# A change to a kernel

A Trainium2 kernel in Tile for eight cores. Each change is traced through the code before it is run; then its result is given, and at the end why.

## The inputs

From the reference program:

~~~python
D_MODEL = 1024
BATCH = 1
SEQ = 256
DEPTH = 2
D_MIX = D_MODEL
D_MLSTM = D_MIX // 2
D_SB = D_MIX - D_MLSTM
H_MLSTM = 4
DH_MLSTM = D_MLSTM // H_MLSTM
H_SB = 8
DH_SB = D_SB // H_SB
CONV_K = 4
MLSTM_CHUNK = 64
SB_BLOCK = 128
P_IN = 4 * D_MLSTM + 2 * H_MLSTM + 3 * D_SB
D_FF_DENSE = 2752
N_EXPERTS = 8
TOP_K = 2
D_FF_EXPERT = 3584
N_DENSE_LAYERS = (DEPTH + 1) // 2
N_MOE_LAYERS = DEPTH // 2
EPS = 1e-6
M_INIT = -1e30
kernel_name = 'hybrid_mlstm_stickbreak_moe'
_drawn_inputs = setup_float32
def setup_float32(seed: int = 0) -> dict:
    key = jax.random.key(0)
    ks = jax.random.split(key, 20)
    f32 = jnp.float32
    nrm = lambda k, shape, fan_in: jax.random.normal(k, shape, f32) * (fan_in ** -0.5)
    return {
        'x': jax.random.normal(ks[0], (BATCH, SEQ, D_MODEL), f32),
        'norm_mix_g': 1.0 + 0.02 * jax.random.normal(ks[1], (DEPTH, D_MODEL), f32),
        'w_in': nrm(ks[2], (DEPTH, D_MODEL, P_IN), D_MODEL),
        'b_igate': 0.1 * jax.random.normal(ks[3], (DEPTH, H_MLSTM), f32),
        'b_fgate': 3.0 + 3.0 * jax.random.uniform(ks[4], (DEPTH, H_MLSTM), f32),
        'conv_w': nrm(ks[5], (DEPTH, CONV_K, 2 * D_MLSTM), CONV_K),
        'conv_b': 0.02 * jax.random.normal(ks[6], (DEPTH, 2 * D_MLSTM), f32),
        'g_mlstm': 1.0 + 0.02 * jax.random.normal(ks[7], (DEPTH, D_MLSTM), f32),
        'g_sb': 1.0 + 0.02 * jax.random.normal(ks[8], (DEPTH, D_SB), f32),
        'w_out': nrm(ks[9], (DEPTH, D_MIX, D_MODEL), D_MIX),
        'norm_ffn_g': 1.0 + 0.02 * jax.random.normal(ks[10], (DEPTH, D_MODEL), f32),
        'ffn_w_gate': nrm(ks[11], (N_DENSE_LAYERS, D_MODEL, D_FF_DENSE), D_MODEL),
        'ffn_w_up': nrm(ks[12], (N_DENSE_LAYERS, D_MODEL, D_FF_DENSE), D_MODEL),
        'ffn_w_down': nrm(ks[13], (N_DENSE_LAYERS, D_FF_DENSE, D_MODEL), D_FF_DENSE),
        'w_router': nrm(ks[14], (N_MOE_LAYERS, D_MODEL, N_EXPERTS), D_MODEL),
        'moe_w_gate': nrm(ks[15], (N_MOE_LAYERS, N_EXPERTS, D_MODEL, D_FF_EXPERT), D_MODEL),
        'moe_w_up': nrm(ks[16], (N_MOE_LAYERS, N_EXPERTS, D_MODEL, D_FF_EXPERT), D_MODEL),
        'moe_w_down': nrm(ks[17], (N_MOE_LAYERS, N_EXPERTS, D_FF_EXPERT, D_MODEL), D_FF_EXPERT),
        'norm_final_g': 1.0 + 0.02 * jax.random.normal(ks[18], (D_MODEL,), f32),
    }
def setup_float32(seed=0):
    import zlib
    import numpy as np
    out = dict(_drawn_inputs(seed))
    spreads = {}
    factors = {'b_igate': 38.205,
     'conv_b': 3.439,
     'g_mlstm': 2.902,
     'norm_final_g': 8.381,
     'g_sb': 3.972,
     'norm_ffn_g': 3.289}
    for name, (base, spread) in spreads.items():
        noise = np.random.default_rng([zlib.crc32(name.encode()), seed]).standard_normal(out[name].shape)
        drawn = base * np.exp(spread * noise) if base else spread * noise
        out[name] = __import__('jax').numpy.asarray(drawn.astype(out[name].dtype))
    for name, factor in factors.items():
        out[name] = (out[name] * factor).astype(out[name].dtype)
    return out
def setup_inputs():
    return {k: jnp.asarray(v).astype(jnp.bfloat16) for k, v in setup_float32(0).items()}
~~~

## The kernel

This version passes the check below.

~~~python
import math
from concourse import bass, mybir
from concourse.masks import make_identity
from concourse.kernels.custom_comms.mesh import tile_mesh_allgather_device, tile_mesh_alltoall_device
G = [list(range(8))]
C3 = ("core_a", "core_b", "hbm")
AF = mybir.ActivationFunctionType
ALU = mybir.AluOpType
BF = mybir.dt.bfloat16
F32 = mybir.dt.float32
EPS = 1e-6
SILU = "silu_and_others"
LNEXP = "natural_log_exp_and_others"
NEG = -1e30
NW = 704
FFT = [(0, 128), (128, 128), (256, 88)]
SLOTS = 128
MINW = 104
def input_shard_spec():
    return {
        "w_out": (None, None, C3),
        "ffn_w_gate": (None, None, C3),
        "ffn_w_up": (None, None, C3),
        "ffn_w_down": (None, C3, None),
        "moe_w_gate": (None, C3, None, None),
        "moe_w_up": (None, C3, None, None),
        "moe_w_down": (None, C3, None, None),
    }
def kernel(tc, ins, outs):
    nc = tc.nc
    V, S, PE, GP = nc.vector, nc.scalar, nc.tensor, nc.gpsimd
    out = outs[0]
    pools = [
        tc.sbuf_pool(name="persist", bufs=1),
        tc.sbuf_pool(name="work", bufs=1),
        tc.psum_pool(name="psum", bufs=1),
    ]
    P, W, PSP = [p.__enter__() for p in pools]
    def ps(shape=(128, 512), dt=F32, tag="ps", bufs=4):
        return PSP.tile(list(shape), dt, name="ps", tag=tag, bufs=bufs)
    cnt = [0]
    def wt(shape, dt, name, bufs=1):
        return W.tile(list(shape), dt, name=name, tag=name, bufs=bufs)
    def allgather(o, i, pat="R p f -> S p R f"):
        tile_mesh_allgather_device(tc, o, i, pat, replica_groups=G)
    manual = tc.manual_schedule(engines={mybir.EngineType.PE, mybir.EngineType.Activation, mybir.EngineType.DVE})
    manual.__enter__()
    def gather2(*items):
        with tc.collective(replica_groups=G, shared_outs=[o for o, _, _ in items], sems=len(items)) as cc:
            for sem, (o, i, pat) in zip(cc.sems, items):
                cc.remote_dma_broadcast_einops(o, i, remote_sem=sem, repeat=pat)
            for sem, (o, i, pat) in zip(cc.sems, items):
                cc.wait_inc(sem, 16, acquire=[o])
    def gate(d, g, why="pace"):
        tc.add_manual_dep(
            d.ins, g.ins.name, mybir.DependencyInfo(mybir.DependencyClass.Sync, mybir.DependencyReason.DATA), reason=why
        )
    epsc = P.tile([128, 1], F32, name="epsc")
    V.memset(epsc[:], EPS)
    lneps = P.tile([128, 1], F32, name="lneps")
    V.memset(lneps[:], math.log(EPS))
    def rsq(o, i, eps=True):
        if eps:
            S.activation(o, i, AF.Ln, bias=epsc[0 : o.shape[0], :])
        else:
            S.activation(o, i, AF.Ln)
        return S.activation(o, o, AF.Exp, scale=-0.5)
    def tt(o, a, b, op):
        V.tensor_tensor(o, a, b, op)
    spid = nc.sync.partition_id()
    vpid = nc.vector.partition_id()
    wide = P.tile([128, 256], BF, name="wide")
    V.memset(wide[:], 0.0)
    iden = P.tile([128, 128], BF, name="iden")
    make_identity(nc, iden[:])
    blk = [None] * 7
    NB = 4
    NEXT = [0]
    def load_next(n, after=None):
        for _ in range(n):
            b, w, a = NEXT[0] // 6, NEXT[0] // 2 % 3, NEXT[0] % 2
            NEXT[0] += 1
            c = slice(512 * b, 512 * b + 512)
            if a == 0:
                if w == 0:
                    blk[b] = []
                shape = [128, 8, 512] if w < 2 else [128, 4, 1024]
                blk[b].append(P.tile(shape, BF, name="mw", tag=("mg", "mu", "md")[w], bufs=NB))
            t = blk[b][w]
            if w < 2:
                src = ins[("moe_w_gate", "moe_w_up")[w]][0, 0, :, c].rearrange("(k p) n -> p k n", p=128)
            else:
                src = ins["moe_w_down"][0, 0, c, :].rearrange("(k p) n -> p k n", p=128)
            h = t.shape[1] // 2
            d = nc.sync.dma_start(out=t[:, a * h : a * h + h], in_=src[:, a * h : a * h + h])
            if after is not None:
                gate(d, after)
    L0cm = tc.sbuf_pool(name="l0", bufs=1, side="right")
    L0 = L0cm.__enter__()
    def load_win(wi, l, eng, pid, after=None, part=None):
        w = ins["w_in"]
        def col(off, n):
            return w[l, :, bass.ds(off, n)].rearrange("(k p) n -> p k n", p=128)
        m = pid // 2
        def one(dst, off, n):
            d = eng.dma_start(out=wi[:, :, dst : dst + n], in_=col(off, n))
            if after is not None:
                gate(d, after)
        if part == 0:
            one(448, pid * 64 + 2056, 64)
            one(512, pid * 64 + 2568, 64)
            one(640, pid * 64 + 1536, 64)
            one(0, m * 128, 128)
            one(128, m * 128 + 512, 128)
            return
        if part is None:
            load_win(wi, l, eng, pid, after, 0)
        one(384, pid * 64 + 3080, 64)
        one(320, pid * 64 + 1024, 64)
        one(256, m * 256 - pid * 64 + 1088, 64)
    nc.scalar.preload_act_table_set(LNEXP)
    ifg = P.tile([128, 2, 8, 8], BF, name="ifg")
    rows0 = L0.tile([8, 128], BF, name="rows0")
    nc.sync.dma_start(out=rows0[:], in_=ins["norm_mix_g"][0, :].rearrange("(k p) -> k p", p=128))
    xt = L0.tile([128, 2, 1024], BF, name="xt", tag="xt")
    for t in range(2):
        nc.sync.dma_start(out=xt[:, t, :], in_=ins["x"][0, t * 128 : (t + 1) * 128, :])
    for l in range(1):
        nc.sync.dma_start(out=ifg[:, l], in_=ins["w_in"][l, :, 2048:2056].rearrange("(k p) n -> p k n", p=128))
    stat = L0.tile([128, 3, 1024], BF, name="stat", tag="fd")
    cwf, gf = stat[0:8, 0, :], stat[32:34]
    cbf = stat[64:65, 0:2, :].rearrange("o l (j c) -> o l j c", j=2)
    bif = L0.tile([33, 2, 4], BF, name="bif")
    nc.sync.dma_start(out=cwf, in_=ins["conv_w"].rearrange("l t c -> (l t) c"))
    nc.sync.dma_start(out=gf[:, 0, 0:512], in_=ins["g_sb"][:, :])
    nc.sync.dma_start(out=gf[:, 0, 512:1024], in_=ins["g_mlstm"][:, :])
    nc.sync.dma_start(out=gf[:, 1, :], in_=ins["norm_ffn_g"][:, :])
    nc.sync.dma_start(out=gf[:, 2, :], in_=ins["norm_mix_g"][:, :])
    nc.sync.dma_start(out=cbf, in_=ins["conv_b"].rearrange("(o l) (j c) -> o l j c", o=1, j=2))
    nc.sync.dma_start(out=bif[0:1], in_=ins["b_igate"].rearrange("(o l) h -> o l h", o=1))
    nc.sync.dma_start(out=bif[32:33], in_=ins["b_fgate"].rearrange("(o l) h -> o l h", o=1))
    rows = L0.tile([8, 5, 128], BF, name="rows")
    small = P.tile([128, 22], F32, name="small")
    smallb = P.tile([128, 2], F32, name="smallb")
    rowb = P.tile([128, 2, 2, 128], BF, name="rowb")
    GP.memset(rowb[:], 0.0)
    c_cw = [[0, 8], [4, 12]]
    c_g, c_gffn, c_gmix = 16, 18, 20
    wi0 = L0.tile([128, 8, NW], BF, name="wi0")
    wi1 = P.tile([128, 8, NW], BF, name="wi1")
    V.memset(wi0[:, :, 576:640], 0.0)
    GP.memset(wi1[:, :, 576:640], 0.0)
    load_win(wi0, 0, nc.sync, spid, part=0)
    load_win(wi0, 0, nc.sync, spid, part=1)
    for l in range(1, 2):
        nc.sync.dma_start(out=ifg[:, l], in_=ins["w_in"][l, :, 2048:2056].rearrange("(k p) n -> p k n", p=128))
    wrb = P.tile([128, 8], BF, name="wrb")
    nc.sync.dma_start(out=wrb[:], in_=ins["w_router"][0, bass.ds(spid * 128, 128), :])
    def load_gfb(after):
        gfb = M.tile([128, 256], BF, name="gfb")
        for q in range(4):
            d = nc.sync.dma_start(
                out=gfb[32 * q : 32 * q + 32, :],
                in_=ins["norm_final_g"][256 * q : 256 * q + 256].rearrange("(o f) -> o f", o=1).to_broadcast([32, 256]),
            )
            gate(d, after)
        return gfb
    def load_wout(l, pool, after=None):
        t = pool.tile([128, 8, 128], BF, name=f"wo{l}")
        for h in range(2):
            d = nc.sync.dma_start(
                out=t[64 - 64 * h : 128 - 64 * h],
                in_=ins["w_out"][l, 512 * h : 512 * h + 512, :].rearrange("(r p) n -> p r n", p=64),
            )
            if after is not None:
                gate(d, after)
        return t
    wo = [load_wout(0, L0), None]
    fg = L0.tile([128, 8, 344], BF, name="fg")
    fu = L0.tile([128, 8, 344], BF, name="fu")
    fd = L0.tile([128, 3, 1024], BF, name="fd", tag="fd")
    nc.sync.dma_start(out=fg[:], in_=ins["ffn_w_gate"][0].rearrange("(k p) n -> p k n", p=128))
    nc.sync.dma_start(out=fu[:], in_=ins["ffn_w_up"][0].rearrange("(k p) n -> p k n", p=128))
    for i, (o, n) in enumerate(FFT):
        nc.sync.dma_start(out=fd[0:n, i, :], in_=ins["ffn_w_down"][0, o : o + n, :])
    load_next(3)
    def tri(name, dt, fill_in, fill_out, pat, cm, op):
        t = P.tile([128, 128], dt, name=name)
        GP.memset(t[:], fill_in)
        GP.affine_select(out=t[:], in_=t[:], compare_op=op, fill=fill_out, base=0, pattern=[[pat, 128]], channel_multiplier=cm)
        return t
    mask_strict = tri("mask_strict", BF, 0.0, NEG, 1, -1, ALU.is_gt)
    mask_incl = tri("mask_incl", BF, 0.0, NEG, 1, -1, ALU.is_ge)
    tri_neg = tri("tri_neg", F32, -1.0, 0.0, -1, 1, ALU.is_ge)
    neg1 = P.tile([128, 128], F32, name="neg1")
    V.memset(neg1[:], -1.0)
    onef = P.tile([128, 128], F32, name="onef")
    V.memset(onef[:], 1.0)
    inv1k = P.tile([128, 128], F32, name="inv1k")
    V.memset(inv1k[:], 1.0 / 1024)
    oneb = P.tile([128, 256], BF, name="oneb")
    V.memset(oneb[:], 1.0)
    mean_s = P.tile([64, 128], BF, name="mean_s")
    V.memset(mean_s[:, 0:64], 1.0 / 64)
    V.memset(mean_s[:, 64:128], 0.0)
    mean_m = P.tile([128, 128], BF, name="mean_m")
    V.memset(mean_m[:, 0:64], 0.0)
    V.memset(mean_m[:, 64:128], 1.0 / 128)
    half1 = P.tile([128, 128], BF, name="half1")
    V.memset(half1[:], 0.0)
    V.memset(half1[0:1, 64:128], 1.0)
    d2b = P.tile([128, 256], BF, name="d2b")
    LA = P.tile([128, 256], F32, name="LA")
    RB = P.tile([128, 256], F32, name="RB")
    part = P.tile([128, 256], F32, name="part")
    for t in (d2b, LA, RB, part):
        GP.memset(t[:], 0.0)
    GP.memset(LA[32:33, :], -1.0)
    GP.memset(RB[0:1, :], 1.0)
    epsh = P.tile([128, 1], F32, name="epsh")
    V.memset(epsh[0:64], EPS)
    V.memset(epsh[64:128], 0.0)
    lno = P.tile([128, 256], F32, name="lno")
    V.memset(lno[0:64], 0.0)
    tri_pos = iota_i = selb = sel17 = fsum = None
    def late_constants():
        nonlocal tri_pos, iota_i, selb, sel17, fsum
        tri_pos = tri("tri_pos", BF, 1.0, 0.0, 1, -1, ALU.is_gt)
        iota_i = P.tile([128, 128], F32, name="iota_i")
        GP.iota(iota_i[:], pattern=[[1, 128]], base=0, channel_multiplier=0, allow_small_or_imprecise_dtypes=True)
        selm = P.tile([128, 32], F32, name="selm")
        V.tensor_reduce(selm[:, 0:16], iden[:].rearrange("p (r j) -> p j r", j=16), mybir.AxisListType.X, ALU.add)
        V.memset(selm[:, 16:32], 0.0)
        selb = P.tile([128, 2, 32], BF, name="selb")
        V.memset(selb[:], 0.0)
        for t in range(2):
            V.tensor_copy(selb[:, t, 16 * t : 16 * t + 16], selm[:, 0:16])
        sel17 = P.tile([128, 17], F32, name="sel17")
        V.tensor_copy(sel17[:, 0:16], selm[:, 0:16])
        V.tensor_copy(sel17[:, 16:17], selm[:, bass.ds(vpid, 1)])
        fsum = P.tile([128, 128], F32, name="fsum")
        for a in range(4):
            for b in range(4):
                V.tensor_scalar(
                    fsum[32 * a : 32 * a + 32, 32 * b : 32 * b + 32], iden[32 * a : 32 * a + 32, 32 * a : 32 * a + 32],
                    1.0 / 1024, None, ALU.mult,
                )
    def gate_cols(l, wi):
        for j, c in enumerate((576, 608)):
            V.tensor_copy(wi[:, :, c : c + 1], ifg[:, l, :, bass.ds(vpid // 2 + 4 * j, 1)])
    def sc(c, p0=0, p1=128):
        return small[p0:p1, c : c + 1]
    def warm(src, n=1):
        pw = ps(tag="warm", bufs=1)
        for _ in range(n):
            PE.matmul(pw[:, 0:256], lhsT=iden[:], rhs=src[:, 0:256], start=True, stop=True)
    warm(wide, 9)
    def own_slices():
        vm2 = vpid // 2
        V.tensor_copy(rows[:, 0:2, :], cwf.rearrange("p (j c) -> p j c", j=2)[:, :, bass.ds(vm2 * 128, 128)])
        V.tensor_copy(
            rows[0:2, 2, :].rearrange("p (j c) -> p j c", j=2),
            gf[:, 0, :].rearrange("p (j c) -> p j c", j=2)[:, :, bass.ds(vpid * 64, 64)],
        )
        V.tensor_copy(rows[0:2, 3:5, :], gf[:, 1:3, bass.ds(vpid * 128, 128)])
        V.tensor_copy(rowb[0:1], cbf[:, :, :, bass.ds(vm2 * 128, 128)])
        for p in (0, 32):
            V.tensor_copy(smallb[p : p + 1, :], bif[p : p + 1, :, bass.ds(vm2, 1)])
    g0 = P.tile([128, 8], F32, name="g0")
    ss = wt([128, 2], F32, "ss")
    rstd_t = wt([128, 2], F32, "rstd_t", 2)
    rstd_b = wt([128, 256], F32, "rstd_b", 2)
    sqx = L0.tile([128, 1024], BF, name="sqx", tag="act")
    xg = L0.tile([128, 8, 256], BF, name="xg", tag="xg")
    xo = L0.tile([128, 2, 128], BF, name="xo")
    hT = wt([128, 256], F32, "hT", 2)
    for t in range(2):
        S.activation(sqx[:], xt[:, t, :], AF.Square, accum_out=ss[:, t : t + 1])
    S.activation(rstd_t[:], ss[:], AF.Ln, scale=1.0 / 1024, bias=epsc[:])
    S.activation(rstd_t[:], rstd_t[:], AF.Exp, scale=-0.5)
    pt = ps((128, 256), BF)
    PE.transpose(pt[:, 0:8], rows0[:], iden[0:8, 0:8])
    V.tensor_copy(g0[:], pt[:, 0:8])
    own_slices()
    for k in range(8):
        pt = ps((128, 256), BF)
        for t in range(2):
            PE.transpose(pt[:, 128 * t : 128 * t + 128], xt[:, t, 128 * k : 128 * k + 128], iden[:])
        if k in (5, 7):
            S.activation(xg[:, k, :], pt[:], AF.Copy, scale=g0[:, k : k + 1])
        else:
            V.tensor_scalar(xg[:, k, :], pt[:], g0[:, k : k + 1], None, ALU.mult)
    gate_cols(0, wi0)
    def stats0():
        pb = ps()
        for t in range(2):
            dg = wt([128, 128], F32, "dg", 2)
            V.tensor_scalar(dg[:], iden[:], rstd_t[:, t : t + 1], None, ALU.mult)
            PE.matmul(pb[:, 128 * t : 128 * t + 128], lhsT=onef[:, 0:128], rhs=dg[:], start=True, stop=True)
        V.tensor_copy(rstd_b[:], pb[:, 0:256])
        return rstd_b, rstd_t
    def own_residual():
        V.tensor_copy(xo[:], xt[:, :, bass.ds(vpid * 128, 128)])
        pt = ps((128, 256), BF)
        for t in range(2):
            PE.transpose(pt[:, 128 * t : 128 * t + 128], xo[:, t, :], iden[:])
        V.tensor_copy(hT[:], pt[:])
    def small_columns():
        pt = ps((128, 256), BF)
        for j in range(5):
            n = 8 if j < 2 else 2
            c = 8 * j if j < 2 else 12 + 2 * j
            PE.transpose(pt[:, c : c + n], rows[0:n, j, :], iden[0:n, 0:n])
        V.tensor_copy(small[:], pt[:, 0:22])
    cdiag = [[[None] * 4 for _ in range(2)] for _ in range(2)]
    cds = [L0.tile([128, 8, 128], BF, name="cd0"), P.tile([128, 8, 128], BF, name="cd1")]
    def conv_diag(l, eng):
        for j in range(2):
            for t in range(4):
                eng.tensor_scalar(cds[l][:, j * 4 + t, :], iden[:], sc(c_cw[l][j] + t), None, ALU.mult)
                cdiag[l][j][t] = cds[l][:, j * 4 + t, :]
    rw = P.tile([128, 16], F32, name="rw")
    rwq = P.tile([128, 16], BF, name="rwq")
    def order(inst, after):
        tc.add_manual_dep(
            inst.ins, after.ins.name, mybir.DependencyInfo(mybir.DependencyClass.NoSync, mybir.DependencyReason.SCHED_ONLY),
            reason="table",
        )
        return inst
    def norm_send(h, gcol):
        hg = wt([128, 256], BF, "hg")
        V.tensor_scalar(hg[:], h[:], gcol, None, ALU.mult)
        sq = wt([128, 256], BF, "sqh")
        S.activation(sq[:], h[:], AF.Square)
        pq = ps()
        PE.matmul(pq[0:1, 0:256], lhsT=oneb[:, 0:1], rhs=sq[:], start=True, stop=True)
        sqr = wt([1, 256], F32, "sqr")
        sent = V.tensor_copy(sqr[:], pq[0:1, 0:256])
        hga = wt([128, 8, 256], BF, "gath", 2)
        gather2((hga[:], hg[:], "R p f -> S p R f"), (part[0:8, :], sqr[:], "R p f -> S (R p) f"))
        warm(hg, 15)
        def stats(need_rt=True):
            pb = ps(tag="acc", bufs=2)
            PE.matmul(pb[:, 0:256], lhsT=inv1k[:], rhs=part[:], start=True, stop=True)
            rb = wt([128, 256], F32, "rstd_b", 2)
            last = rsq(rb[:], pb[:, 0:256])
            if not need_rt:
                return rb, last
            p2 = ps(tag="acc", bufs=2)
            for t in range(2):
                PE.matmul(p2[:, t : t + 1], lhsT=part[:, 128 * t : 128 * t + 128], rhs=inv1k[:, 0:1], start=True, stop=True)
            rt = wt([128, 2], F32, "rstd_t", 2)
            rsq(rt[:], p2[:, 0:2])
            return rb, rt
        return hga, stats, sent
    def mixer(l, wi, xr, stats):
        def proj(o, c0, n):
            for k in range(8):
                m = PE.matmul(o, lhsT=wi[:, k, c0 : c0 + n], rhs=xr[:, k, :], start=(k == 0), stop=(k == 7))
            return m
        def acc(o, w, x, start=False, stop=False):
            PE.matmul(o, lhsT=w, rhs=x, start=start, stop=stop, skip_group_check=True)
        H0, H1, F = slice(0, 64), slice(64, 128), slice(32, 33)
        qn = wt([128, 2, 260], BF, "qn")
        GP.memset(qn[:, :, 0:3], 0.0)
        if l:
            gate_cols(1, wi1)
        psb = ps()
        mm = proj(psb[:, 0:256], 448, 128)
        rb, rt = stats()
        po = ps()
        proj(po[:, 0:256], 576, 128)
        sbq = wt([64, 256], BF, "sbq")
        sbk = wt([64, 256], BF, "sbk")
        V.scalar_tensor_tensor(sbq[:], psb[H0, 0:256], 0.125, rb[H0], ALU.mult, ALU.mult)
        tt(sbk[:], psb[H1, 0:256], rb[H1], ALU.mult)
        pqk = ps()
        proj(pqk[:, 0:256], 0, 128)
        oif = wt([128, 256], F32, "oif")
        tt(oif[:], po[:, 0:256], rb[:], ALU.mult)
        if l == 0:
            small_columns()
        fa = wt([33, 256], F32, "fa")
        bfc, bic = smallb[32:33, l : l + 1], smallb[0:1, l : l + 1]
        S.activation(fa[F], oif[F], AF.Abs, bias=bfc)
        S.activation(fa[F], fa[F], AF.Exp, scale=-1.0)
        S.activation(fa[F], fa[F], AF.Ln, bias=1.0)
        mn = wt([33, 256], F32, "mn")
        V.tensor_scalar(mn[F], oif[F], bfc, 0.0, ALU.add, ALU.min)
        z = ps(tag="z", bufs=1)
        acc(z[:, 0:128], iden[:], mask_strict[:], start=True)
        acc(z[:, 256:384], iden[:], mask_strict[:])
        acc(z[:, 0:256], sbk[:, 0:128], sbq[:])
        acc(z[:, 256:384], sbk[:, 128:256], sbq[:, 128:256])
        proj(pqk[:, 256:512], 128, 128)
        if l == 0:
            conv_diag(0, V)
            own_residual()
        tt(qn[:, 0, 3:259], pqk[:, 0:256], rb[:], ALU.mult)
        za = wt([128, 384], F32, "za")
        S.activation(za[:], z[:, 0:384], AF.Abs)
        S.activation(za[:], za[:], AF.Exp, scale=-1.0)
        S.activation(za[:], za[:], AF.Ln, bias=1.0)
        tt(mn[F], mn[F], fa[F], ALU.subtract)
        tt(qn[:, 1, 3:259], pqk[:, 256:512], rb[:], ALU.mult)
        pc = ps()
        for j in range(2):
            for t in range(4):
                PE.matmul(pc[:, 256 * j : 256 * j + 256], lhsT=cdiag[l][j][t], rhs=qn[:, j, t : t + 256], start=(t == 0), stop=False)
            PE.matmul(pc[:, 256 * j : 256 * j + 256], lhsT=rowb[:, l, j, :], rhs=oneb[:], start=False, stop=True)
        Fr = wt([1, 256], F32, "Fr")
        V.tensor_tensor_scan(Fr[:], mn[F], wide[F], 0.0, ALU.add, ALU.add)
        S.activation(lno[H1], oif[H1], AF.Exp, scale=-1.0)
        S.activation(lno[H1], lno[H1], AF.Ln, bias=1.0)
        sp = wt([128, 384], F32, "sp")
        V.scalar_tensor_tensor(sp[:], z[:, 0:384], 0.0, za[:], ALU.max, ALU.add)
        pv = ps()
        def values(t):
            for k in range(8):
                PE.matmul(
                    pv[:, 256 * t : 256 * t + 192], lhsT=xr[:, k, 128 * t : 128 * t + 128], rhs=wi[:, k, 256:448],
                    start=(k == 0), stop=(k == 7),
                )
        values(0)
        acc(z[:, 0:256], tri_neg[:], sp[:, 0:256])
        acc(z[:, 256:384], tri_neg[:], sp[:, 256:384])
        acc(z[:, 128:256], neg1[:], sp[:, 256:384], stop=True)
        ec = wt([128, 512], F32, "ec")
        S.activation(ec[:], pc[:], AF.Exp, scale=-1.0)
        S.activation(ec[:], ec[:], AF.Ln, bias=1.0)
        S.activation(ec[:], ec[:], AF.Exp, scale=-1.0)
        V.scalar_tensor_tensor(LA[0:1], oif[0:1], bic, Fr[:], ALU.add, ALU.subtract)
        V.tensor_tensor_scan(RB[32:33], LA[0:1], LA[0:1], -3.0e38, ALU.max, ALU.max)
        pd = ps()
        acc(pd[:, 0:128], iden[:], mask_incl[:], start=True)
        acc(pd[:, 256:384], iden[:], mask_incl[:])
        acc(pd[:, 0:256], LA[:, 0:128], RB[:])
        acc(pd[:, 256:384], LA[:, 128:256], RB[:, 128:256], stop=True)
        values(1)
        vm = wt([128, 2, 192], BF, "vm")
        aT = wt([128, 384], BF, "aT")
        S.activation(aT[:], z[:, 0:384], AF.Exp)
        wd = wt([128, 384], F32, "wd")
        S.activation(wd[:], pd[:, 0:384], AF.Exp)
        for t in range(2):
            S.activation(vm[:, t, :], pv[:, 256 * t : 256 * t + 192], AF.Copy, scale=rt[:, t : t + 1])
        qk = wt([128, 512], BF, "qk")
        tt(qk[:], pc[:], ec[:], ALU.mult)
        nm = wt([1, 256], F32, "nm")
        tt(nm[:], Fr[:], RB[32:33], ALU.add)
        em = wt([1, 256], F32, "em")
        S.activation(em[:], nm[:], AF.Exp, scale=-2.0, bias=lneps[0:1])
        pS = ps()
        PE.matmul(pS[:, 0:256], lhsT=qk[:, 256:384], rhs=qk[:, 0:256], start=True, stop=True)
        PE.matmul(pS[:, 256:384], lhsT=qk[:, 384:512], rhs=qk[:, 128:256], start=True, stop=True)
        sw = wt([128, 384], BF, "sw")
        V.scalar_tensor_tensor(sw[:], pS[:, 0:384], 128.0 ** -0.5, wd[:], ALU.mult, ALU.mult)
        pn = ps()
        pden = ps()
        PE.matmul(pden[0:1, 0:256], lhsT=oneb[:, 0:1], rhs=sw[:, 0:256], start=True, stop=False)
        PE.matmul(pden[0:1, 128:256], lhsT=oneb[:, 0:1], rhs=sw[:, 256:384], start=False, stop=True)
        pnf = ps()
        PE.matmul(pnf[:, 0:256], lhsT=vm[:, 0, 0:128], rhs=sw[:, 0:256], start=True, stop=False)
        PE.matmul(pnf[:, 128:256], lhsT=vm[:, 1, 0:128], rhs=sw[:, 256:384], start=False, stop=True)
        PE.matmul(pn[H0, 0:256], lhsT=vm[:, 0, 128:192], rhs=aT[:, 0:256], start=True, stop=False, skip_group_check=True)
        PE.matmul(pn[H0, 128:256], lhsT=vm[:, 1, 128:192], rhs=aT[:, 256:384], start=False, stop=True, skip_group_check=True)
        d2 = wt([1, 256], F32, "d2")
        S.activation(d2[:], pden[0:1, 0:256], AF.Square, scale=EPS ** 0.5)
        sqn = wt([128, 256], BF, "sqn")
        S.activation(sqn[:], pnf[:, 0:256], AF.Square)
        sqs = wt([64, 256], BF, "sqs")
        S.activation(sqs[:], pn[H0, 0:256], AF.Square)
        PE.matmul(pn[H1, 0:256], lhsT=vm[:, 0, 64:128], rhs=sw[:, 0:256], start=True, stop=False, skip_group_check=True)
        PE.matmul(pn[H1, 128:256], lhsT=vm[:, 1, 64:128], rhs=sw[:, 256:384], start=False, stop=True, skip_group_check=True)
        tt(d2b[0:1], d2[:], em[:], ALU.max)
        pm = ps()
        PE.matmul(pm[:, 0:256], lhsT=mean_s[0:64, :], rhs=sqs[:], start=True, stop=False)
        PE.matmul(pm[:, 0:256], lhsT=mean_m[:], rhs=sqn[:], start=False, stop=False)
        PE.matmul(pm[:, 0:256], lhsT=half1[:], rhs=d2b[:], start=False, stop=True)
        warm(sqn, 15)
        dd = wt([128, 256], F32, "dd")
        S.activation(dd[:], pm[:, 0:256], AF.Ln, bias=epsh[:])
        V.scalar_tensor_tensor(dd[:], dd[:], -0.5, lno[:], ALU.mult, ALU.subtract)
        S.activation(dd[:], dd[:], AF.Exp)
        mixed = wt([128, 256], BF, "mixed")
        sent = V.scalar_tensor_tensor(mixed[:], pn[:, 0:256], sc(c_g + l), dd[:], ALU.mult, ALU.mult)
        load_next(1 + l, sent)
        warm(mixed, 15)
        return mixed
    def out_proj(l, mixed, h):
        mx = wt([128, 8, 256], BF, "gath", 2)
        allgather(mx[:], mixed[:])
        po = ps()
        for r in range(8):
            PE.matmul(po[:, 0:256], lhsT=wo[l][:, r, :], rhs=mx[:, r, :], start=(r == 0), stop=(r == 7))
        warm(mx[:, 0], 7)
        hn = wt([128, 256], F32, "hT", 2)
        tt(hn[:], po[:, 0:256], h[:], ALU.add)
        return hn
    mixed = mixer(0, wi0, xg, stats0)
    late_constants()
    h = out_proj(0, mixed, hT)
    conv_diag(1, GP)
    GP.memset(rw[:], 0.0)
    GP.tensor_scalar(rw[:, 0:8], wrb[:], sc(c_gffn + 1), None, ALU.mult)
    GP.memset(rwq[:], 0.0)
    GP.memset(rwq[:, 8:9], 1.0)
    hga, stats, sent = norm_send(h, sc(c_gffn))
    load_win(wi1, 1, nc.sync, spid, sent)
    load_next(2, sent)
    act = L0.tile([128, 3, 256], BF, name="act", tag="act")
    for i, (o, n) in enumerate(FFT):
        pg = ps()
        for c0, w in ((0, fg), (256, fu)):
            for k in range(8):
                mm = PE.matmul(pg[0:n, c0 : c0 + 256], lhsT=w[:, k, o : o + n], rhs=hga[:, k, :], start=(k == 0), stop=(k == 7))
        if i == 0:
            rb, last = stats(False)
            last = order(S.preload_act_table_set(SILU), last)
        t1 = wt([128, 256], F32, "ft1", 2)
        tt(t1[0:n], pg[0:n, 0:256], rb[0:n], ALU.mult)
        last = order(S.activation(t1[0:n], t1[0:n], AF.Silu), last)
        u1 = wt([128, 256], F32, "fu1", 2)
        tt(u1[0:n], pg[0:n, 256:512], rb[0:n], ALU.mult)
        tt(act[0:n, i, :], t1[0:n], u1[0:n], ALU.mult)
    order(S.preload_act_table_set(LNEXP), last)
    snd = L0.tile([128, 8, 256], BF, name="snd", tag="xt")
    rcv = L0.tile([128, 8, 256], BF, name="rcv", tag="xg")
    pds = [ps() for _ in range(4)]
    for i, (o, n) in enumerate(FFT):
        if i == 2:
            warm(fd[:, 0], 1)
        for r in range(8):
            PE.matmul(
                pds[r // 2][:, 256 * (r % 2) : 256 * (r % 2) + 256], lhsT=fd[0:n, i, 128 * r : 128 * r + 128], rhs=act[0:n, i, :],
                start=(i == 0 and r % 2 == 0), stop=(i == 2), skip_group_check=True,
            )
    for r2 in range(4):
        o = snd[:, 2 * r2 : 2 * r2 + 2, :]
        sent = (S.copy if r2 % 2 else V.tensor_copy)(o, pds[r2][:].rearrange("p (a b) -> p a b", a=2))
    load_next(1, sent)
    warm(fd[:, 0], 20)
    tile_mesh_alltoall_device(tc, rcv[:], snd[:], replica_groups=G)
    pr = ps()
    for r in range(8):
        PE.matmul(pr[:, 0:256], lhsT=iden[:], rhs=rcv[:, r, :], start=(r == 0), stop=(r == 7))
    hn = wt([128, 256], F32, "hT", 2)
    warm(rcv[:, 0], 7)
    tt(hn[:], pr[:, 0:256], h[:], ALU.add)
    h = hn
    hga, stats, sent = norm_send(h, sc(c_gmix + 1))
    wo[1] = load_wout(1, P, sent)
    load_next(9, sent)
    L0cm.__exit__(None, None, None)
    Mcm = tc.sbuf_pool(name="moe", bufs=1, side="right")
    M = Mcm.__enter__()
    mixed = mixer(1, wi1, hga, stats)
    h = out_proj(1, mixed, h)
    def mt(shape, dt, name, bufs=1, tag=None):
        return M.tile(list(shape), dt, name=name, tag=tag or name, bufs=bufs)
    sq = mt([128, 256], BF, "sqh")
    S.activation(sq[:], h[:], AF.Square)
    hb = mt([128, 2, 256], BF, "hb")
    V.tensor_scalar(hb[:, 0, :], h[:], sc(c_gffn + 1), None, ALU.mult)
    V.tensor_copy(
        hb[:, 1, :].rearrange("p (t s i) -> p t s i", t=2, i=16), h[:].rearrange("p (s t i) -> p t s i", t=2, i=16)
    )
    pl = ps()
    PE.matmul(pl[0:16, 0:256], lhsT=rw[:], rhs=h[:], start=True, stop=False)
    PE.matmul(pl[0:16, 0:256], lhsT=rwq[:], rhs=sq[:], start=False, stop=True)
    plr = mt([16, 256], F32, "plr")
    V.tensor_copy(plr[:], pl[0:16, 0:256])
    pt = ps((128, 512), BF)
    for j in range(2):
        for t in range(2):
            PE.transpose(pt[:, 256 * j + 128 * t : 256 * j + 128 * t + 128], hb[:, j, 128 * t : 128 * t + 128], iden[:])
    ht = mt([128, 256], BF, "ht")
    last = S.copy(ht[:], pt[:, 0:256])
    lpart = mt([128, 256], F32, "lpart")
    hta = mt([128, 8, 256], BF, "hta", tag="hr")
    gather2((lpart[:], plr[:], "R p f -> S (R p) f"), (hta[:], ht[:], "R p f -> S p R f"))
    warm(hb[:, 0], 10)
    hz = mt([128, 2, 128], BF, "hz")
    V.tensor_copy(hz[:], pt[:, 256:512].rearrange("p (t f) -> p t f", t=2))
    plg = ps()
    for t in range(2):
        lastmm = PE.matmul(plg[:, 32 * t : 32 * t + 17], lhsT=lpart[:, 128 * t : 128 * t + 128], rhs=sel17[:], start=True, stop=True)
    load_next(2, last)
    gfb = load_gfb(last)
    load_next(24 - NEXT[0], last)
    lg = mt([128, 2, 32], F32, "lg")
    V.tensor_copy(lg[:, :, 0:17], plg[:, 0:64].rearrange("p (a b) -> p a b", a=2)[:, :, 0:17])
    r2t = mt([128, 2], F32, "r2t")
    S.activation(r2t[:], plg[:, 0:64].rearrange("p (a b) -> p a b", a=2)[:, :, 8], AF.Ln, scale=1.0 / 1024, bias=epsc[:])
    S.activation(r2t[:], r2t[:], AF.Exp, scale=-0.5)
    warm(hb[:, 0], 6)
    m8 = mt([128, 2, 8], F32, "m8")
    for t in range(2):
        V.max(m8[:, t, :], lg[:, t, 0:8])
    msk = mt([128, 2], F32, "msk")
    tt(msk[:], lg[:, :, 16], m8[:, :, 1], ALU.is_ge)
    mskb = mt([128, 2], BF, "mskb")
    V.tensor_copy(mskb[:], msk[:])
    pp = ps()
    PE.matmul(pp[:, 0:2], lhsT=tri_pos[:], rhs=mskb[:], start=True, stop=False, skip_group_check=True)
    PE.matmul(pp[:, 1:2], lhsT=oneb[:, 0:128], rhs=mskb[:, 0:1], start=False, stop=False, skip_group_check=True)
    for t in range(2):
        PE.matmul(pp[:, 2:3], lhsT=oneb[:, 0:128], rhs=mskb[:, t : t + 1], start=False, stop=(t == 1), skip_group_check=True)
    warm(hb[:, 0], 6)
    yt = mt([128, 2, 8, 128], BF, "yt")
    hv = hta[:].rearrange("p r (t f) -> p r t f", t=2)
    def scale_tokens(t, hf):
        o, i = yt[:, t, 4 * hf : 4 * hf + 4], hv[:, 4 * hf : 4 * hf + 4, t, :]
        if t:
            return V.tensor_scalar(o, i, r2t[:, t : t + 1], None, ALU.mult)
        return S.activation(o, i, AF.Copy, scale=r2t[:, t : t + 1])
    scale_tokens(0, 0)
    scale_tokens(1, 0)
    last = scale_tokens(0, 1)
    pos = mt([128, 3], F32, "pos")
    V.tensor_copy(pos[:], pp[:, 0:3])
    comb = mt([128, 2], F32, "comb")
    def combine():
        dl = mt([128, 2, 2], F32, "dl")
        tt(dl[:, 0, :], m8[:, :, 1], m8[:, :, 0], ALU.subtract)
        tt(dl[:, 1, :], lg[:, :, 16], m8[:, :, 0], ALU.subtract)
        for i in range(2):
            tt(dl[:, i, :], dl[:, i, :], r2t[:], ALU.mult)
        last = S.activation(dl[:], dl[:], AF.Exp)
        V.tensor_scalar(dl[:, 0, :], dl[:, 0, :], 1.0, None, ALU.add)
        V.reciprocal(dl[:, 0, :], dl[:, 0, :])
        tt(comb[:], dl[:, 1, :], dl[:, 0, :], ALU.mult)
        tt(comb[:], comb[:], msk[:], ALU.mult)
        return last
    def dispatch(ps_, ysel, first):
        Pm = mt([128, 2, 128], BF, "Pm")
        for t in range(2):
            V.tensor_scalar(Pm[:, t, :], iota_i[:], ps_[:, t : t + 1], msk[:, t : t + 1], ALU.is_equal, ALU.mult)
        if first:
            scale_tokens(1, 1)
            ci = mt([1, 2], mybir.dt.int32, "ci")
            V.tensor_copy(ci[:, 0:1], pos[0:1, 2:3])
            V.tensor_scalar(ci[:, 1:2], pos[0:1, 2:3], 1.0 * MINW, 1.0 * SLOTS, ALU.max, ALU.min)
        for q in range(2):
            pg = ps()
            for k in range(4):
                for t in range(2):
                    PE.matmul(pg[:, 128 * k : 128 * k + 128], lhsT=yt[:, t, 4 * q + k, :], rhs=Pm[:, t, :], start=(t == 0), stop=(t == 1))
            o = ysel[:, 4 * q : 4 * q + 4, :]
            i = pg[:].rearrange("p (k s) -> p k s", k=4)
            V.tensor_copy(o[:, 0:2], i[:, 0:2])
            S.copy(o[:, 2:4], i[:, 2:4])
        if first:
            width = nc.values_load(
                ci[0:1, 1:2], engines=(mybir.EngineType.PE,), min_val=MINW, max_val=SLOTS,
                skip_runtime_bounds_check_because="clamped on chip",
            )
            PE.move_shape([SHAPE], [[(1, width)]])
            return nc.values_load(
                ci[0:1, 0:1], min_val=0, max_val=256, skip_runtime_bounds_check_because="a count of 256 tokens"
            )
    def scatter_weights(ps_):
        Pc = mt([128, 2, 128], BF, "Pc")
        for t in range(2):
            V.tensor_scalar(Pc[:, t, :], iota_i[:], ps_[:, t : t + 1], comb[:, t : t + 1], ALU.is_equal, ALU.mult)
        return Pc
    def scatter_matrix(Pc, pct):
        pt = ps((128, 256), BF)
        for t in range(2):
            PE.transpose(pt[:, 128 * t : 128 * t + 128], Pc[:, t, :], iden[:])
        V.tensor_copy(pct[:].rearrange("p (t s i) -> p t s i", t=2, i=16), pt[:].rearrange("p (s t i) -> p t s i", t=2, i=16))
    SHAPE = PE.shape_register(0)
    pgs = []
    def hidden(g, u, f0, ysel, last=None, step=None):
        if step is None:
            pg = ps()
        elif step < 2:
            pg = ps(tag="warm" if step else "z", bufs=1)
            pgs.append(pg)
        else:
            pg = pgs[step % 2]
        for i in range(2):
            c = slice(128 * (f0 + i), 128 * (f0 + i) + 128)
            for c0, w in ((0, g), (256, u)):
                for k in range(8):
                    o, x = pg[:, c0 + 128 * i : c0 + 128 * i + 128], ysel[:, k, :]
                    if step is not None and step >= 2:
                        o, x = o.shape_from_register(SHAPE), x.shape_from_register(SHAPE)
                    PE.matmul(o, lhsT=w[:, k, c], rhs=x, start=(k == 0), stop=(k == 7))
        sg = mt([128, 256], F32, "sg", 2)
        act = S.activation(sg[:], pg[:, 0:256], AF.Silu)
        if last is not None:
            order(act, last)
        ma = mt([128, 256], BF, "ma", 2)
        tt(ma[:], sg[:], pg[:, 256:512], ALU.mult)
        return ma, act
    def experts(ysel, last):
        pdn = [ps(tag="acc", bufs=2) for _ in range(2)]
        def down(f2, ma, hfs=(0, 1)):
            for hf in hfs:
                for i in range(2):
                    f4 = 2 * (f2 % 2) + i
                    PE.matmul(
                        pdn[hf][:], lhsT=ma[:, 128 * i : 128 * i + 128], rhs=blk[f2 // 2][2][:, f4, 512 * hf : 512 * hf + 512],
                        start=(f2 == 0 and i == 0), stop=(f2 == 13 and i == 1),
                    )
        prev = None
        for f2 in range(14):
            b = f2 // 2
            if f2 % 2 == 0 and b >= 4:
                load_next(6)
            ma, last = hidden(blk[b][0], blk[b][1], 2 * (f2 % 2), ysel, last, f2)
            if f2:
                down(f2 - 1, prev)
            if f2 == 1:
                pc = scatter_weights(pos)
            if f2 == 2:
                scatter_matrix(pc, pct)
            prev = ma
        yo = mt([128, 1024], BF, "yo")
        for hf in range(2):
            down(13, prev, (hf,))
            c = 512 * hf
            V.tensor_copy(yo[:, c : c + 256], pdn[hf][:, 0:256])
            last = order(S.copy(yo[:, c + 256 : c + 512], pdn[hf][:, 256:512]), last)
        return yo, last
    ysel = mt([128, 8, 128], BF, "ysel")
    pct = mt([128, 256], BF, "pct")
    count = dispatch(pos, ysel, True)
    last = combine()
    last = order(S.preload_act_table_set(SILU), last)
    yo, last = experts(ysel, last)
    s2 = mt([128, 2, 1024], BF, "s2")
    r2 = mt([128, 2, 1024], BF, "r2", tag="hr")
    for hf in range(2):
        for t in range(2):
            po = ps()
            PE.matmul(po[:], lhsT=pct[:, 128 * t : 128 * t + 128], rhs=yo[:, 512 * hf : 512 * hf + 512], start=True, stop=True)
            (S.copy if t else V.tensor_copy)(s2[:, t, 512 * hf : 512 * hf + 512], po[:])
    own = s2[:, :, bass.ds(vpid * 128, 128)]
    tt(own, own, hz[:], ALU.add)
    with tc.If(count > SLOTS):
        pos2 = mt([128, 2], F32, "pos2")
        V.tensor_scalar(pos2[:], pos[:, 0:2], -1.0 * SLOTS, None, ALU.add)
        ysel2 = mt([128, 8, 128], BF, "ysel")
        pct2 = mt([128, 256], BF, "pct")
        dispatch(pos2, ysel2, False)
        scatter_matrix(scatter_weights(pos2), pct2)
        acc = mt([128, 1024], F32, "acc")
        V.memset(acc[:], 0.0)
        with tc.For_i(0, 14, 1) as it:
            g = P.tile([128, 8, 256], BF, name="g2", tag="mg", bufs=NB)
            u = P.tile([128, 8, 256], BF, name="u2", tag="mu", bufs=NB)
            d = P.tile([128, 2, 1024], BF, name="d2", tag="md", bufs=NB)
            for o, n in ((g, "moe_w_gate"), (u, "moe_w_up")):
                nc.sync.dma_start(out=o[:], in_=ins[n][0, 0, :, bass.ds(it * 256, 256)].rearrange("(k p) n -> p k n", p=128))
            nc.sync.dma_start(out=d[:], in_=ins["moe_w_down"][0, 0, bass.ds(it * 256, 256), :].rearrange("(k p) n -> p k n", p=128))
            ma = hidden(g, u, 0, ysel2)[0]
            for hf in range(2):
                po = ps()
                for i in range(2):
                    PE.matmul(po[:], lhsT=ma[:, 128 * i : 128 * i + 128], rhs=d[:, i, 512 * hf : 512 * hf + 512], start=(i == 0), stop=(i == 1))
                o = acc[:, 512 * hf : 512 * hf + 512]
                tt(o, po[:], o, ALU.add)
        yo2 = mt([128, 1024], BF, "yo")
        V.tensor_copy(yo2[:], acc[:])
        for t in range(2):
            for hf in range(2):
                po = ps()
                PE.matmul(po[:], lhsT=pct2[:, 128 * t : 128 * t + 128], rhs=yo2[:, 512 * hf : 512 * hf + 512], start=True, stop=True)
                o = s2[:, t, 512 * hf : 512 * hf + 512]
                tt(o, po[:], o, ALU.add)
    tick = mt([1, 1], BF, "tick")
    last = S.copy(tick[:], s2[0:1, 0, 0:1])
    order(S.preload_act_table_set(LNEXP), last)
    tile_mesh_alltoall_device(tc, r2[:], s2[:], "R (S p) t f -> S (R p) t f", replica_groups=G)
    pf = ps()
    for q in range(4):
        for t in range(2):
            PE.matmul(
                pf[32 * q : 32 * q + 32, 0:256], lhsT=selb[:, t, :], rhs=r2[:, t, 256 * q : 256 * q + 256],
                start=(t == 0), stop=(t == 1), tile_position=(0, 32 * q),
            )
    fsq = mt([128, 256], BF, "fsq")
    fss = mt([128, 1], F32, "fss")
    S.activation(fsq[:], pf[:, 0:256], AF.Square, accum_out=fss[:])
    pfs = ps()
    PE.matmul(pfs[:, 0:1], lhsT=fsum[:], rhs=fss[:], start=True, stop=True)
    frs = mt([128, 1], F32, "frs")
    rsq(frs[:], pfs[:, 0:1])
    yf = mt([128, 256], BF, "yf")
    V.scalar_tensor_tensor(yf[:], pf[:, 0:256], frs[:], gfb[:], ALU.mult, ALU.mult)
    fin = mt([128, 8, 256], BF, "fin")
    allgather(fin[:], yf[:])
    for q in range(4):
        dst = out[0, :, 256 * q : 256 * q + 256].rearrange("(r p) f -> p r f", p=32)
        (nc.sync if q % 2 else nc.scalar).dma_start(out=dst, in_=fin[32 * q : 32 * q + 32, :, :])
    manual.__exit__(None, None, None)
    Mcm.__exit__(None, None, None)
    for p in reversed(pools):
        p.__exit__(None, None, None)
~~~

## The check

Each version is built for the chip and then run in the instruction-level simulator with its race detector on. The run must end, and the outputs must be finite and agree with the reference within bounds. A version can fail by a data race, a semaphore race, a deadlock, NaN or inf, wrong values, a read of memory that it has not written, or a refusal by the build. The simulator fills memory that was never written with NaN and refuses most reads of bytes that still belong to an earlier tile. Tile gives a tile its slot at its first write; tiles of one tag take their slots in the order in which the code first writes them, while other ready work may be reordered; a deadlock over slots is found when the kernel is built.

## Change 1, to the kernel above

~~~diff
--- before.py
+++ after.py
@@ -131,14 +131,6 @@
     cwf, gf = stat[0:8, 0, :], stat[32:34]
     cbf = stat[64:65, 0:2, :].rearrange("o l (j c) -> o l j c", j=2)
     bif = L0.tile([33, 2, 4], BF, name="bif")
-    nc.sync.dma_start(out=cwf, in_=ins["conv_w"].rearrange("l t c -> (l t) c"))
-    nc.sync.dma_start(out=gf[:, 0, 0:512], in_=ins["g_sb"][:, :])
-    nc.sync.dma_start(out=gf[:, 0, 512:1024], in_=ins["g_mlstm"][:, :])
-    nc.sync.dma_start(out=gf[:, 1, :], in_=ins["norm_ffn_g"][:, :])
-    nc.sync.dma_start(out=gf[:, 2, :], in_=ins["norm_mix_g"][:, :])
-    nc.sync.dma_start(out=cbf, in_=ins["conv_b"].rearrange("(o l) (j c) -> o l j c", o=1, j=2))
-    nc.sync.dma_start(out=bif[0:1], in_=ins["b_igate"].rearrange("(o l) h -> o l h", o=1))
-    nc.sync.dma_start(out=bif[32:33], in_=ins["b_fgate"].rearrange("(o l) h -> o l h", o=1))
     rows = L0.tile([8, 5, 128], BF, name="rows")
     small = P.tile([128, 22], F32, name="small")
     smallb = P.tile([128, 2], F32, name="smallb")
@@ -266,6 +258,14 @@
         V.tensor_copy(rowb[0:1], cbf[:, :, :, bass.ds(vm2 * 128, 128)])
         for p in (0, 32):
             V.tensor_copy(smallb[p : p + 1, :], bif[p : p + 1, :, bass.ds(vm2, 1)])
+    GP.dma_start(out=bif[0:1], in_=ins["b_igate"].rearrange("(o l) h -> o l h", o=1))
+    GP.dma_start(out=bif[32:33], in_=ins["b_fgate"].rearrange("(o l) h -> o l h", o=1))
+    GP.dma_start(out=cwf, in_=ins["conv_w"].rearrange("l t c -> (l t) c"))
+    GP.dma_start(out=cbf, in_=ins["conv_b"].rearrange("(o l) (j c) -> o l j c", o=1, j=2))
+    GP.dma_start(out=gf[:, 0, 0:512], in_=ins["g_sb"][:, :])
+    GP.dma_start(out=gf[:, 0, 512:1024], in_=ins["g_mlstm"][:, :])
+    GP.dma_start(out=gf[:, 1, :], in_=ins["norm_ffn_g"][:, :])
+    GP.dma_start(out=gf[:, 2, :], in_=ins["norm_mix_g"][:, :])
     g0 = P.tile([128, 8], F32, name="g0")
     ss = wt([128, 2], F32, "ss")
     rstd_t = wt([128, 2], F32, "rstd_t", 2)
@@ -281,7 +281,6 @@
     pt = ps((128, 256), BF)
     PE.transpose(pt[:, 0:8], rows0[:], iden[0:8, 0:8])
     V.tensor_copy(g0[:], pt[:, 0:8])
-    own_slices()
     for k in range(8):
         pt = ps((128, 256), BF)
         for t in range(2):
@@ -379,6 +378,7 @@
         oif = wt([128, 256], F32, "oif")
         tt(oif[:], po[:, 0:256], rb[:], ALU.mult)
         if l == 0:
+            own_slices()
             small_columns()
         fa = wt([33, 256], F32, "fa")
         bfc, bic = smallb[32:33, l : l + 1], smallb[0:1, l : l + 1]
~~~

### Trace

1. The diff, in order.
 - Hunk 1 removes eight `nc.sync.dma_start` calls. They filled `cwf`, `gf`, `cbf` (all views of `stat`, `L0.tile([128, 3, 1024], BF, name="stat", tag="fd")`) and `bif`, ahead of `rows` and the weight loads.
 - Hunk 2 adds the same eight loads as `GP.dma_start`, after `own_slices` is defined and before `g0`. Destinations: `bif` rows 0 and 32, `stat` partitions 0-7, 64 and 32-33.
 - Hunk 3 removes the call `own_slices()` after `V.tensor_copy(g0[:], pt[:, 0:8])`.
 - Hunk 4 puts `own_slices()` in `mixer`, under `if l == 0:`, before `small_columns()`. It writes `rows`, `rowb` and `smallb`.
 - Tags touched by the moved loads: "fd" (through `stat`) and `bif`'s own tag. No PSUM bank, shape or hand-written semaphore changes.

2. Legality of the new queue. Each load is BF to BF, with no cast, transpose or accumulate. The Trainium skill's DMA page allows plain DMAs from GpSimd, which take the software path. The destinations are SBUF rows with the partition in dim 0: `gf[:, 0, 0:512]` covers partitions 32-33, and `cbf` is one partition with 2 x 2 x 512 elements. The source patterns are character for character the old ones. Nothing here gives the build a reason to refuse an operand.

3. Coverage of the bytes. Does the new block still fill all that `own_slices` reads?
 - `cwf` is (2·4) x 1024 = 8 rows of 1024, all written.
 - `gf[:, 0]` is written in halves 0:512 and 512:1024. `gf[:, 1]` and `gf[:, 2]` are whole rows.
 - `cbf` takes 2 layers x 1024.
 - `bif[0:1]` and `bif[32:33]` are the two rows read by `for p in (0, 32)`.
 All eight loads are present, so no part is left unwritten by omission.

4. `bif` and its slot. Its tag defaults to its own name and no other tile uses that tag. Its first write simply comes later, and its only reader is the moved `own_slices`. There is no conflict.

5. The order of `own_slices` and its readers inside `mixer`.
 - `rows` is read by the PE transposes in `small_columns()`, called on the next line.
 - `smallb` is first read at `bfc, bic = smallb[32:33, ...]` and `S.activation(fa[F], oif[F], AF.Abs, bias=bfc)`, after the call.
 - `rowb` is first read in the `pc` group (`lhsT=rowb[:, l, j, :]`), later still. Its zero fill `GP.memset(rowb[:], 0.0)` stands far earlier.
 - `small` columns 0-21 are written by `small_columns` before `conv_diag(0, V)`.
 In code order every reader follows its writer, and Tile derives the waits. On DVE the new neighbours are `tt(oif[:], ...)` before and the `small` copy after, and neither shares bytes with the copies. This closes.

6. The slot of `stat`. Tag "fd" is used by two L0 tiles: `stat` and `fd = L0.tile([128, 3, 1024], BF, name="fd", tag="fd")`. The pool has `bufs=1` and neither call overrides it, so one slot of 3·1024·2 = 6144 bytes per partition serves both. A tile takes the slot at its first write. Which tile is written first now?
 - Before the change: `dma_start(out=cwf)` on the sync queue preceded `nc.sync.dma_start(out=fd[0:n, i, :], ...)`. So `stat` held the slot first, and `fd` waited for the readers of `stat` in `own_slices`.
 - After the change: going down the code from the `stat` call, `cwf`, `gf` and `cbf` are only views. No memset touches `stat`. The loop `for i, (o, n) in enumerate(FFT)` writes `fd[0:128, 0]`, `fd[0:128, 1]` and `fd[0:88, 2]`. Then come `load_next(3)`, the masks, the constants, `gate_cols`, `warm(wide, 9)` and the definition of `own_slices`. Only after those does `GP.dma_start(out=cwf, ...)` make the first write to `stat`.
 So `fd` is first written before `stat`, and tiles of one tag are first written in code order.

7. When does `fd` give up the slot? Its accessors after the loads are:
 - the down projection, `lhsT=fd[0:n, i, 128 * r : 128 * r + 128]`, for i = 0, 1, 2 and r = 0..7, that is 24 matmuls;
 - `warm(fd[:, 0], 1)` at i = 2;
 - `warm(fd[:, 0], 20)` after `load_next(1, sent)`.
 The release depends on all of them, and the last is the twenty-matmul warm just before `tile_mesh_alltoall_device`. `stat` can be written only after that.

8. What must happen before those matmuls? They take `rhs=act[0:n, i, :]`. `act` comes from `hga`, which `norm_send(h, sc(c_gffn))` gathers. `h` is the result of `out_proj(0, mixed, hT)`, and `mixed` is the last tile of `mixer(0, wi0, xg, stats0)`. Inside that mixer:
 - `own_slices()` reads `cwf`, `gf` and `cbf`;
 - `small_columns()` transposes `rows` into `small`;
 - `conv_diag(0, V)` uses `small`, and `sc(c_g + l)` scales `mixed`.
 The chain is: `stat` load, `own_slices`, `small`, `mixed`, `h`, `hga`, `act`, `fd` matmuls, release of `fd`, `stat` load. It returns to its start.

9. Could reordering break that chain? Step 8 is made of data dependences, so moving ready work does not help. PE, Activation and DVE are also under `tc.manual_schedule`, so PE keeps the `small_columns` transposes ahead of the down projection and DVE keeps `own_slices` ahead of everything after it. The GpSimd queue could issue the `stat` loads early only if `stat` took the slot ahead of `fd`, which the order of first writes forbids. A second slot would part them, but `bufs=1` gives none. The cycle does not depend on timing.

10. Remaining places.
 - Other tags shared in L0 ("xt", "xg", "act") keep their order: `xt` before `snd`, `xg` before `rcv`, `sqx` before `act`.
 - Removing the early `own_slices()` leaves no wait unpaired, since no hand-written semaphore goes with it.
 - The GpSimd queue now carries these loads ahead of `conv_diag(1, GP)`. With the first `stat` write blocked, later GpSimd work that needs these loads, such as `conv_diag(1, GP)` through `small`, can be held too, which only adds to the stall.
 - A stale read of `fd` bytes through `stat` is not met, because the slot wait comes first.

11. Weighing. The operands, coverage and reader order hold. The single slot of tag "fd" does not: `fd` takes it first and is freed only by work that needs `stat`. The cycle exists on every schedule and is the kind that shows up when the kernel is built, ahead of any value or race question. The forecast is a deadlock over the slot of tag "fd", reported at build time.

Verdict before the run: it deadlocks (chance of passing: 3 in 100).

### Result

The version deadlocked.

~~~text
concourse.bass_interp.DeadlockException: Deadlock detected!
Tile qn_832 (needed by I-833, InstMemset from kernel.py::364) is waiting for a slot of tag 'qn' (without tag= or offset=, a tile's tag is its name) of pool 'work' (bufs=1); all of that tag's slots are held by qn_285.
Tile stat_131 (needed by I-226, InstDMACopy from kernel.py::263) is waiting for a slot of tag 'fd' of pool 'l0' (bufs=1); all of that tag's slots are held by fd_158.
If the tiles on a line above must be live at the same time, raise bufs= for their tag or give some of them another tag.
Core 0, ins I-328, InstTensorCopy from kernel.py::252 deadlocked waiting for instruction I-226, InstDMACopy from kernel.py::263 to complete in instruction I-328
Core 0, ins I-329, InstTensorCopy from kernel.py::253 deadlocked waiting for instruction I-228, InstDMACopy from kernel.py::265 to complete in instruction I-329
Core 0, ins I-329, InstTensorCopy from kernel.py::253 deadlocked waiting for instruction I-229, InstDMACopy from kernel.py::266 to complete in instruction I-329
Core 0, ins I-329, InstTensorCopy from kernel.py::253 deadlocked waiting for instruction I-328, InstTensorCopy from kernel.py::252 to start in instruction I-329
Core 0, ins I-330, InstTensorCopy from kernel.py::257 deadlocked waiting for instruction I-230, InstDMACopy from kernel.py::267 to complete in instruction I-330
Core 0, ins I-330, InstTensorCopy from kernel.py::257 deadlocked waiting for instruction I-231, InstDMACopy from kernel.py::268 to complete in instruction I-330
Core 0, ins I-330, InstTensorCopy from kernel.py::257 deadlocked waiting for instruction I-329, InstTensorCopy from kernel.py::253 to start in instruction I-330
Core 0, ins I-331, InstTensorCopy from kernel.py::258 deadlocked waiting for instruction I-227, InstDMACopy from kernel.py::264 to complete in instruction I-331
[cut]
~~~

## Trying a fix

Step 6 names the fault: `stat_131`, needed by I-226 (the moved `cwf` load), waits for tag 'fd' of pool 'l0', `bufs=1`, held by `fd_158`. `qn_832`, the layer 1 memset behind `qn_285`, follows from it. The `fd` loads must come after the `stat` loads; a second slot costs 6144 bytes.

~~~diff
--- before.py
+++ after.py
@@ -174,6 +174,4 @@
     nc.sync.dma_start(out=fg[:], in_=ins["ffn_w_gate"][0].rearrange("(k p) n -> p k n", p=128))
     nc.sync.dma_start(out=fu[:], in_=ins["ffn_w_up"][0].rearrange("(k p) n -> p k n", p=128))
-    for i, (o, n) in enumerate(FFT):
-        nc.sync.dma_start(out=fd[0:n, i, :], in_=ins["ffn_w_down"][0, o : o + n, :])
     load_next(3)
     def tri(name, dt, fill_in, fill_out, pat, cm, op):
@@ -267,4 +265,6 @@
     GP.dma_start(out=gf[:, 1, :], in_=ins["norm_ffn_g"][:, :])
     GP.dma_start(out=gf[:, 2, :], in_=ins["norm_mix_g"][:, :])
+    for i, (o, n) in enumerate(FFT):
+        nc.sync.dma_start(out=fd[0:n, i, :], in_=ins["ffn_w_down"][0, o : o + n, :])
     g0 = P.tile([128, 8], F32, name="g0")
     ss = wt([128, 2], F32, "ss")
~~~

`stat` now takes the slot first, and `fd` waits only for the copies in `own_slices`, which need `wi0`, `xg` and small loads issued earlier. The down projection comes later, so no cycle remains. The SBUF total is unchanged; a separate tag would add 6144 bytes where the tiles already come near 208 KiB. The residual risk is an ordering fault of the GpSimd loads or the sync queue that the deadlock hid. Chance of passing: 90 in 100.

The patched version passed the check.

The run confirms that `stat` first and `fd` second removes the deadlock, and that nothing hidden behind it fails the check; the patched version was not run on a chip. The patch cures the fault and keeps the whole change. The `fd` loads give up their place ahead of `load_next(3)` and wait for the later `own_slices()`. Moving the GpSimd loads of `stat` above the `fd` loads would be another place to mend, untested.

## Why change 1 failed

Tiles of one tag take their slots at first write, in code order, and keep them until their last use. This is the stated slot rule, applied to a pool with `bufs=1`. Before the change the `cwf` load on `nc.sync` stood ahead of the `fd` loads, so `fd` waited for `own_slices()`, which needs nothing from `fd`.

On a chip. The build stops while the instructions are being ordered, so no program exists and nothing reaches a chip.

The trace in hindsight. The forecast was right, and by the real cause. Steps 6 to 8 decided it: the inverted first writes, the release of `fd`, and the chain back to `stat`. The recount agrees: 3·1024·2 = 6144 bytes, 3·8 = 24 down matmuls, then a warm of 20.

The result bears out step 6, since the deadlock names `fd_158` as holder. Step 10's remark that the blocked `stat` write can hold later GpSimd work is not settled by the message: the memset I-833 is reported as waiting for the slot of tag `qn`, a wait that the trace did not foresee. The trace named no second fault, and the patched version showed none.

To carry over. When a load is moved later, find every tile that shares its tag and `bufs` slot, and compare first writes in code order; if the other tile is now first, check whether its release waits, by data or by the order of an engine, for work that needs the moved load.
